# A change to a kernel

A Trainium2 kernel in Tile. Each change is traced through the code before it is run; then its result is given, and at the end why.

## The inputs

From the reference program:

~~~python
D_MODEL = 1024
BATCH = 1
SEQ = 1024
DEPTH = 2
HEAD_DIM = 64
N_GROUPS = 4
GROUP_WIDTH = D_MODEL // N_GROUPS
N_GROUP_HEADS = GROUP_WIDTH // HEAD_DIM
N_IN_SLICES = 13
D_IN = N_IN_SLICES * GROUP_WIDTH
D_FF = 4 * D_MODEL
CONV_WIDTH = 4
RG_LRU_C = 8.0
RET_CHUNK = 128
HGRN_CHUNK = 64
SB_BLOCK = 128
ROPE_BASE = 10000.0
LN_EPS = 1e-5
NORM_EPS = 1e-6
GATE_FLOOR = 1e-30
DEEPNORM_ALPHA = (2 * DEPTH) ** 0.25
DEEPNORM_BETA = (8 * DEPTH) ** -0.25
kernel_name = "hybrid_rglru_retention_stickbreak_hgrn2"
_drawn_inputs = setup_inputs
def setup_inputs(seed: int = 0) -> dict:
    key = jax.random.key(seed)
    ks = jax.random.split(key, 24)
    f32 = jnp.float32
    nrm = lambda k, shape, s: jax.random.normal(k, shape, f32) * s
    lam_u = jax.random.uniform(ks[10], (DEPTH, GROUP_WIDTH), f32, minval=0.9, maxval=0.999)
    lam_p = lam_u ** (1.0 / RG_LRU_C)
    return {
        "x": jax.random.normal(ks[0], (BATCH, SEQ, D_MODEL), f32),
        "ln_in_g": 1.0 + nrm(ks[1], (D_MODEL,), 0.02),
        "ln_in_b": nrm(ks[2], (D_MODEL,), 0.02),
        "w_in": nrm(ks[3], (DEPTH, D_MODEL, D_IN), D_MODEL ** -0.5),
        "conv_w": nrm(ks[4], (DEPTH, CONV_WIDTH, GROUP_WIDTH), CONV_WIDTH ** -0.5),
        "conv_b": nrm(ks[5], (DEPTH, GROUP_WIDTH), 0.02),
        "rg_wa": nrm(ks[6], (DEPTH, N_GROUP_HEADS, HEAD_DIM, HEAD_DIM), HEAD_DIM ** -0.5),
        "rg_ba": nrm(ks[7], (DEPTH, N_GROUP_HEADS, HEAD_DIM), 0.1),
        "rg_wx": nrm(ks[8], (DEPTH, N_GROUP_HEADS, HEAD_DIM, HEAD_DIM), HEAD_DIM ** -0.5),
        "rg_bx": nrm(ks[9], (DEPTH, N_GROUP_HEADS, HEAD_DIM), 0.1),
        "rg_lambda": jnp.log(lam_p) - jnp.log1p(-lam_p),
        "ret_norm_g": 1.0 + nrm(ks[11], (DEPTH, GROUP_WIDTH), 0.02),
        "hgrn_lb_logits": nrm(ks[12], (DEPTH, GROUP_WIDTH), 0.5),
        "hgrn_norm_g": 1.0 + nrm(ks[13], (DEPTH, GROUP_WIDTH), 0.02),
        "w_out": nrm(ks[14], (DEPTH, D_MODEL, D_MODEL), D_MODEL ** -0.5 * DEEPNORM_BETA),
        "ln1_g": 1.0 + nrm(ks[15], (DEPTH, D_MODEL), 0.02),
        "ln1_b": nrm(ks[16], (DEPTH, D_MODEL), 0.02),
        "w_up": nrm(ks[17], (DEPTH, D_MODEL, D_FF), D_MODEL ** -0.5),
        "w_down": nrm(ks[18], (DEPTH, D_FF, D_MODEL), D_FF ** -0.5 * DEEPNORM_BETA),
        "ln2_g": 1.0 + nrm(ks[19], (DEPTH, D_MODEL), 0.02),
        "ln2_b": nrm(ks[20], (DEPTH, D_MODEL), 0.02),
    }
def setup_inputs(seed=0):
    import zlib
    import numpy as np
    out = dict(_drawn_inputs(seed))
    spreads = {}
    factors = {'conv_b': 3.026, 'rg_ba': 8.0, 'rg_bx': 8.0, 'ret_norm_g': 8.0, 'hgrn_norm_g': 8.0}
    for name, (base, spread) in spreads.items():
        noise = np.random.default_rng([zlib.crc32(name.encode()), seed]).standard_normal(out[name].shape)
        drawn = base * np.exp(spread * noise) if base else spread * noise
        out[name] = __import__('jax').numpy.asarray(drawn.astype(out[name].dtype))
    for name, factor in factors.items():
        out[name] = (out[name] * factor).astype(out[name].dtype)
    return out
~~~

## The kernel

This version passes the check below. Parts that the changes do not touch are left out, as marked.

~~~python
from contextlib import ExitStack, nullcontext
import numpy as np
import concourse.bass as bass
import concourse.tile as tile
from concourse import mybir
from concourse._compat import with_exitstack
F32 = mybir.dt.float32
F32R = mybir.dt.float32r
BF16 = mybir.dt.bfloat16
U8 = mybir.dt.uint8
I32 = mybir.dt.int32
AF = mybir.ActivationFunctionType
ALU = mybir.AluOpType
AX = mybir.AxisListType
P = 128
S = 1024
DM = 1024
DEPTH = 2
KT = DM // P
NT = S // P
GW = 256
NH = 4
DH = 64
DFF = 4096
LN_EPS = 1e-5
NORM_EPS = 1e-6
GATE_FLOOR = 1e-30
ALPHA = (2 * DEPTH) ** 0.25
LEVELS = (1, 2, 4, 8, 16, 32)
NRAW, NW, NM, NZ = 2, 4, 13, 13
NPG, NPS, NPT, NPO = 3, 2, 2, 1
(A_X, A_G, R_Q, R_K, R_V, R_G, S_Q, S_K, S_V, D_Q, D_F, D_V, D_G) = range(13)
R_CW, R_CB, R_BA, R_BX, R_LAM, R_RG, R_HG, R_LB, N_ROWS = 0, 16, 20, 24, 28, 32, 36, 40, 44
@with_exitstack
def trunk_kernel(ctx, tc, x, ln_in_g, ln_in_b, w_in, conv_w, conv_b, rg_wa, rg_ba, rg_wx, rg_bx, rg_lambda,
# ... lines 36 to 38 left out
    V, A, T = nc.vector, nc.scalar, nc.tensor
    cpool = ctx.enter_context(tc.tile_pool(name="const", bufs=1))
    big = ctx.enter_context(tc.tile_pool(name="big", bufs=1))
    mid = ctx.enter_context(tc.tile_pool(name="mid", bufs=1))
    sm = ctx.enter_context(tc.tile_pool(name="small", bufs=8))
    pg = ctx.enter_context(tc.tile_pool(name="pg", bufs=NPG, space=bass.MemoryType.PSUM))
    pm = ctx.enter_context(tc.tile_pool(name="pm", bufs=1, space=bass.MemoryType.PSUM))
    dpool = ctx.enter_context(tc.tile_pool(name="spill", bufs=1, space=bass.MemoryType.DRAM))
    AHEAD = 3
    FIRST = ((0, 1), (1, 2), (2, 4), (4, 6), (6, 8))
    PROD = lambda s, n: t_m(s, n)
    def t_act(dt, shape, nm):
        return big.tile(shape, dt, tag="act", name=nm, bufs=8)
    def t_raw(nm):
        return big.tile([P, 1024], F32, tag="wraw", name=nm, bufs=NRAW)
    def t_w(nm):
        return big.tile([P, 1024], F32R, tag="w", name=nm, bufs=2 * NW)
    def t_z(shape, nm, dt=F32):
        return big.tile(shape, dt, tag="z", name=nm, bufs=NZ)
    def t_u(dt, shape, nm):
        return big.tile(shape, dt, tag="u", name=nm, bufs=4)
    def t_m(shape, nm):
        return mid.tile(shape, F32, tag="m", name=nm, bufs=NM)
    def t_s(shape, nm):
        return sm.tile(shape, F32, tag="s", name=nm, bufs=10)
    def p_g():
        return pg.tile([P, 512], F32, tag="g", name="pg")
    def p_s():
        return pm.tile([P, 512], F32, tag="s", name="ps", bufs=NPS)
    def p_t():
        return pm.tile([P, 512], F32, tag="t", name="pt", bufs=NPT)
    def p_o():
        return pm.tile([P, 512], F32, tag="o", name="po", bufs=NPO)
    def weave(*gens):
        gens = list(gens)
        while gens:
            gens = [g for g in gens if next(g, g) is not g]
    def boost():
        return tc.high_priority()
    K = {}
    K["eps"] = cpool.tile([P, 1], F32, name="eps")
    K["mv"], K["rs"] = cpool.tile([P, NT, 2], F32, name="mv"), cpool.tile([P, NT], F32, name="rs")
    V.memset(K["eps"], LN_EPS)
    A.activation(t_s([P, 1], "warm"), K["eps"], AF.Sqrt)
    def bcast_rows(vec):
        t = t_z([P, DM], "lnp")
        nc.sync.dma_start(out=t, in_=vec.rearrange("(o d) -> o d", o=1).to_broadcast([P, DM]))
        return t
    def rsqrt_small(var, scale, eps, n, nm):
        ve = t_s([P, n], nm + "ve")
        V.tensor_scalar(out=ve, in0=var, scalar1=scale, scalar2=eps, op0=ALU.mult, op1=ALU.add)
        r, t = t_s([P, n], nm + "r"), t_s([P, n], nm + "t")
        V.tensor_scalar(out=r.bitcast(I32), in0=ve.bitcast(I32), scalar1=1, scalar2=None, op0=ALU.logical_shift_right)
        V.tensor_scalar(out=r.bitcast(I32), in0=r.bitcast(I32), scalar1=-1.0, scalar2=float(0x5F3759DF),
                        op0=ALU.mult, op1=ALU.add)
        for _ in range(3):
            V.tensor_tensor(out=t, in0=r, in1=r, op=ALU.mult)
            V.scalar_tensor_tensor(out=t, in0=t, scalar=-0.5, in1=ve, op0=ALU.mult, op1=ALU.mult)
            V.scalar_tensor_tensor(out=r, in0=t, scalar=1.5, in1=r, op0=ALU.add, op1=ALU.mult)
        return r
    def ln_stats(zs, mv=None, r=None):
        n = len(zs)
        st = t_s([P, n, 2, 6], "lnst")
# ... lines 102 to 115 left out
        return mv[:, :, 0], r
    def ln_unit(zs):
        mean, r = ln_stats(zs)
        for i, z in enumerate(zs):
            V.tensor_scalar(out=z, in0=z, scalar1=mean[:, i:i + 1], scalar2=r[:, i:i + 1], op0=ALU.subtract,
                            op1=ALU.mult)
    def ln_full(z, gb, bb, dst, last):
        mean, r = ln_stats([z])
        w = 512 if last else DM
        for o in range(0, DM, w):
            c = slice(o, o + w)
            V.scalar_tensor_tensor(out=z[:, c], in0=z[:, c], scalar=mean, in1=gb[:, c], op0=ALU.subtract, op1=ALU.mult)
            V.scalar_tensor_tensor(out=z[:, c], in0=z[:, c], scalar=r, in1=bb[:, c], op0=ALU.mult, op1=ALU.add)
            nc.sync.dma_start(out=dst[:, c], in_=z[:, c])
    class Act:
        def __init__(self, nm):
            self.hi = [[None] * 2 for _ in range(2)]
            self.lo = [[None] * 2 for _ in range(2)]
            self.nm = nm
        def alloc(self, half, g):
            if self.hi[half][g] is None:
                self.hi[half][g] = t_act(F32R, [P, 4, 512], f"{self.nm}h{half}{g}")
                self.lo[half][g] = t_act(F32R, [P, 4, 512], f"{self.nm}l{half}{g}")
            return self.hi[half][g], self.lo[half][g]
        def get(self, which, kt, half):
            return (self.hi if which == 0 else self.lo)[half][kt // 4][:, kt % 4, :]
    def to_act(act, zs, nt, gcol, bcol, keep=None):
        half, o, n = nt // 4, (nt % 4) * P, len(zs)
        kn = 4 // n
        for g in range(KT // kn):
            pt = p_t().rearrange("p (k c) -> p k c", k=kn)
            k0 = kn * g
            if keep is None:
                h32 = t_m([P, kn, n * P], "h32")
            else:
                h32 = keep[half][k0 // 4][:, k0 % 4:k0 % 4 + kn, o:o + n * P]
            for j in range(kn):
                k = k0 + j
                for i in range(n):
                    T.transpose(pt[:, j, i * P:(i + 1) * P], zs[i][:, k * P:(k + 1) * P], ident)
                if n == 1 and j % 2:
                    V.tensor_scalar(out=h32[:, j, :], in0=pt[:, j, :], scalar1=gcol[:, k:k + 1],
                                    scalar2=bcol[:, k:k + 1], op0=ALU.mult, op1=ALU.add)
                else:
                    A.activation(h32[:, j, :], pt[:, j, :], AF.Identity, scale=gcol[:, k:k + 1], bias=bcol[:, k:k + 1])
            hi, lo = act.alloc(half, k0 // 4)
            hs, ls = [t[:, k0 % 4:k0 % 4 + kn, o:o + n * P] for t in (hi, lo)]
            A.activation(hs, h32, AF.Copy)
            V.tensor_tensor(out=ls, in0=h32, in1=hs.bitcast(F32), op=ALU.subtract)
    def split_w(raw, nm, first=True):
        hi, lo = t_w(nm + "h"), t_w(nm + "l")
        with boost() if first else nullcontext():
            A.activation(hi, raw, AF.Copy)
            V.tensor_tensor(out=lo, in0=raw, in1=hi.bitcast(F32), op=ALU.subtract)
        return hi, lo
# ... lines 171 to 183 left out
    def load_rows(w, r0, nm):
        raw = t_raw(nm)
        nc.sync.dma_start(out=raw, in_=w[r0:r0 + P, :])
        return split_w(raw, nm)
    def mm3(ps, pairs):
        n = len(pairs)
        for i, ((ah, al), (bh, bl)) in enumerate(pairs):
            T.matmul(ps, ah, bh, start=(i == 0), stop=False)
            T.matmul(ps, ah, bl, start=False, stop=False)
            T.matmul(ps, al, bh, start=False, stop=(i == n - 1))
    def mm3_on(ps, pairs, first):
        n = len(pairs)
        for i, ((ah, al), (bh, bl)) in enumerate(pairs):
            for j, (a, b) in enumerate(((ah, bh), (ah, bl), (al, bh))):
                T.matmul(ps, a, b, start=(first and i == 0 and j == 0), stop=(i == n - 1 and j == 2),
                         skip_group_check=not first)
    def gemm_cm(w, mt, act, half):
        ps = p_g()
        c = slice(mt * P, mt * P + P)
        mm3(ps, [((w[k][0][:, c], w[k][1][:, c]), (act.get(0, k, half), act.get(1, k, half))) for k in range(KT)])
        return ps
    def gemm_tm(ps, w, act, nt):
        half, t = nt // 4, slice((nt % 4) * P, (nt % 4) * P + P)
        mm3(ps, [((act.get(0, k, half)[:, t], act.get(1, k, half)[:, t]), w[k])
                 for k in range(KT)])
    def gemm_tm_pair(w, act, pr):
        ps = p_g().rearrange("p (t c) -> p t c", t=2)
        for i in range(2):
            gemm_tm(ps[:, i, :], w, act, 2 * pr + i)
        return ps
    def rows_to_cols(col, rows):
        n = rows.shape[0]
        pt = p_t()
        T.transpose(pt[:, :n], rows, ident[:n, :n])
        A.activation(col, pt[:, :n], AF.Copy)
    def load_ln_params(nm, g, b, eng):
        g, b = [ap.rearrange("(r p) -> r p", p=P) if len(ap.shape) == 1 else ap.rearrange("l (k p) -> (l k) p", p=P)
                for ap in (g, b)]
        n = g.shape[0]
        rows = t_m([2 * n, P], "lnrow")
        for i, ap in enumerate((g, b)):
            eng.dma_start(out=rows[n * i:n * i + n, :], in_=ap)
        col = cpool.tile([P, 2 * n], F32, name=nm)
        rows_to_cols(col, rows)
        return col[:, :n], col[:, n:]
    def load_params():
# ... lines 230 to 239 left out
        col = cpool.tile([P, N_ROWS], F32, name="pcol")
        rows_to_cols(col, rows)
        lam = col[:, R_LAM:R_LAM + 4]
        cf = cpool.tile([P, 2, 4], F32, name="cf")
# ... lines 244 to 263 left out
        lb = cpool.tile([P, 2, 2, 2], F32, name="lb")
# ... lines 265 to 269 left out
    def seg(s, kt=None):
        return [(s * GW, GW)] if kt is None else [(s * GW + kt * P, P)]
    def proj_d(l, act, vt, gt):
        def spread(dst, ps, pr, fn):
            pv = ps.rearrange("p t (hp h e) -> p t hp h e", hp=2, h=2)
            c0 = 4 * (pr % 2)
            dv = dst[pr // 2][:, c0:c0 + 4].rearrange("p (t par) hp e -> p t par hp e", par=2)
            for par in range(2):
                for h in range(2):
                    fn(dv[DH * h:DH * h + DH, :, par], pv[DH * par:DH * par + DH, :, :, h, :])
        def silu(d, s_):
            A.activation(d, s_, AF.Sigmoid)
            V.tensor_tensor(out=d, in0=s_, in1=d, op=ALU.mult)
# ... lines 283 to 291 left out
    def mixer_d(l, act, vt, gt):
# ... lines 293 to 310 left out
        def unit(hp, half, q, k, f, state):
# ... lines 312 to 315 left out
            def pairs():
                for c in range(8):
                    for h in range(2):
                        yield c, hr[h], slice(c * DH, (c + 1) * DH)
            def scores():
                ps = p_s().rearrange("p (c t) -> p c t", c=8)
                for c, r, cs in pairs():
                    T.matmul(ps[r, c, :], k[r, cs], q[r, cs], start=True, stop=True)
                return ps
            def sums(prod, n):
                ps = p_s()[:, :n]
                T.matmul(ps, K["ones"], prod[:, :n], start=True, stop=True)
                return ps
# ... lines 329 to 391 left out
            if half == 0:
                V.memset(st[:, 0, :], 0.0)
                s_out = sm.tile([P, DH], F32, tag="dso", name="dso", bufs=2)
# ... lines 395 to 403 left out
            yield
            po = p_o().rearrange("p (c e) -> p c e", c=8)
            for c in range(8):
                for r in hr:
                    T.matmul(po[r, c, :], at[r, c, :], v[r, c, :], start=True, stop=False)
                for r in hr:
                    T.matmul(po[r, c, :], q[r, c * DH:(c + 1) * DH], st[r, c, :], start=False, stop=True)
            yield
            ym = at
# ... lines 413 to 418 left out
            yield
            pt = p_t().rearrange("p (i h t) -> p i h t", i=4, h=2)
            for i in range(4):
                T.transpose(pt[:, i], ym[:, 2 * i:2 * i + 2, :].rearrange("p c e -> p (c e)"), ident)
# ... lines 423 to 428 left out
        for hp in range(2):
            q, k, f = proj_qf(hp)
            with boost():
                state = []
                weave(*[unit(hp, h, q[h], k[h], f[h], state) for h in range(2)])
        return y
    def mixer_c(l, act):
        vt = t_u(F32, [P, 8, 256], "cv")
        def proj_v():
            w = load_cols(w_in[l], seg(S_V), "wc")
            for pr in range(4):
                A.activation(vt[:, 2 * pr:2 * pr + 2, :], gemm_tm_pair(w, act, pr), AF.Copy)
# ... lines 441 to 461 left out
        def block(hp, nb, q, k, po):
            L = (nb + 1) * P
            segs = [(0, L)] if L <= 512 else [(512, L), (0, 512)]
            carry = [None, None]
            for (k0, k1) in segs:
# ... lines 467 to 470 left out
                for par in range(2):
                    pz = p_s()
                    qb = q[par][:, nb * P:(nb + 1) * P]
                    T.matmul(pz[:, :wd], qb, k[par][:, k0:k1], start=True, stop=False)
                    T.matmul(pz[:, :wd], qb, k[2 + par][:, k0:k1], start=False, stop=not diag)
                    if diag:
                        T.matmul(pz[:, wd - P:wd], K["ident16"], K["neg16"], start=False, stop=True)
                    a, s = t_m([P, 512], "ca"), t_m([P, 512], "cs")
                    A.activation(a[:, :wd], pz[:, :wd], AF.Sigmoid, scale=-0.125)
# ... lines 480 to 483 left out
                    V.tensor_tensor(out=s[:, :wd - 1], in0=s[:, :wd - 1], in1=a[:, 1:wd], op=ALU.mult)
                    if not diag:
                        V.tensor_tensor(out=s[:, wd - 1:wd], in0=s[:, wd - 1:wd], in1=carry[par], op=ALU.mult)
                    if k0 > 0:
                        cc = t_s([P, 1], "cc")
                        V.tensor_copy(cc, a[:, 0:1])
                        carry[par] = cc
                    pt = p_t()
                    for j in range(n):
                        T.transpose(pt[:, j * P:(j + 1) * P], s[:, j * P:(j + 1) * P], ident)
                    wt = a
                    A.activation(wt[:, :wd], pt[:, :wd], AF.Copy)
                    wts.append(wt)
                for j in range(n):
                    kb = k0 // P + j
                    for par in range(2):
                        e = (2 * hp + par) * DH
                        T.matmul(po[DH * par:DH * par + DH, (nb % 4) * P:(nb % 4 + 1) * P],
                                 vt[:, kb, e:e + DH], wts[par][:, j * P:(j + 1) * P],
                                 start=(diag and j == 0), stop=(k0 == 0 and j == n - 1))
        def pair(hp, q, k):
            for half in range(2):
                po = p_o()
                for nb in range(4 * half, 4 * half + 4):
                    block(hp, nb, q, k, po)
                A.activation(y[:, hp, half * 512:half * 512 + 512], po, AF.Copy)
        q0, k0 = proj_qk(0)
        proj_v()
        y = t_u(F32, [P, 2, S], "yc")
        with boost():
            pair(0, q0, k0)
        q1, k1 = proj_qk(1)
        with boost():
            pair(1, q1, k1)
        return y
    def proj_b(l, act, which, dst):
        for s in which:
            i = (s - R_Q) % 2
            w = load_cols(w_in[l], seg(s), "wb")
            for pr in range(4):
                ps = gemm_tm_pair(w, act, pr)
                d = dst[pr][:, i]
                if s == R_G:
                    A.activation(d, ps, AF.Sigmoid)
                    V.tensor_tensor(out=d, in0=ps, in1=d, op=ALU.mult)
                else:
                    A.activation(d, ps, AF.Copy)
    def rotary(qk):
        wk = t_u(F32, [P, 2, 2, 512], "rot")
        for pr in range(4):
            for which in range(2):
                ct = wk[:, which, 0].rearrange("p (y h d) -> p y h d", y=2, d=32)
                tb = wk[:, which, 1].rearrange("p (h two d) -> p h two d", two=2, d=32)
                nc.sync.dma_start(out=ct, in_=c_rot[pr, which])
                d = qk[pr][:, which].rearrange("p t (h two d) -> p (t h) two d", two=2, d=32)
                V.tensor_tensor(out=tb[:, :, 0, :], in0=d[:, :, 1, :], in1=ct[:, 1], op=ALU.mult)
# ... lines 540 to 543 left out
    def mixer_b(l, qk, vg, y):
        st = sm.tile([P, 2, P], F32, tag="bst", name="bst", bufs=1)
        V.memset(st, 0.0)
        def core(pr):
            po = p_o().rearrange("p (t c) -> p t c", t=2)
            for t in range(2):
                pt = p_t().rearrange("p (a c) -> p a c", a=4)
                for i in range(2):
                    for hp in range(2):
# ... lines 553 to 557 left out
                for h in range(2):
                    r = slice(DH * h, DH * h + DH)
                    psc = p_s()[:, :256].rearrange("p (hp i) -> p hp i", hp=2)
                    for hp in range(2):
                        T.matmul(psc[:, hp, :], qT[r, 2 + hp, :], qT[r, hp, :], start=True, stop=True)
                    V.tensor_tensor(out=scv[:, :, h, :], in0=psc, in1=K["decay"][:, h], op=ALU.mult)
                for hp in range(2):
                    T.matmul(po[:, t, P * hp:P * hp + P], qT[:, hp, :], st[:, hp, :], start=True, stop=False)
                    for h in range(2):
                        hc = slice(P * hp + DH * h, P * hp + DH * h + DH)
                        T.matmul(po[:, t, hc], sc[:, 2 * hp + h, :], vg[pr][:, 0, t, hc], start=False, stop=(h == 1))
                if pr == 3 and t == 1:
                    continue
                pk = p_t()
                for h in range(4):
                    hr = slice(DH * (h % 2), DH * (h % 2) + DH)
# ... lines 574 to 584 left out
        def finish(pr, ym):
# ... lines 586 to 594 left out
            V.tensor_tensor(out=ym, in0=ym, in1=vg[pr][:, 1], op=ALU.mult)
            pt = p_t().rearrange("p (hp t c) -> p hp t c", hp=2, t=2)
            for hp in range(2):
                for t in range(2):
# ... lines 599 to 602 left out
        for pr in range(4):
            nxt = core(pr + 1) if pr < 3 else None
            finish(pr, o)
            o = nxt
            yield
    def proj_a(l, act):
        xs, gs = [], []
        for kt in range(2):
            w = load_cols(w_in[l], seg(A_X, kt) + seg(A_G, kt), "wa")
            xa, g = t_z([P, S], "axa"), t_z([P, S], "ag")
            for half in range(2):
                hs = slice(512 * half, 512 * half + 512)
                A.activation(xa[:, hs], gemm_cm(w, 0, act, half), AF.Copy)
                A.activation(g[:, hs], gemm_cm(w, 1, act, half), AF.Gelu_apprx_tanh)
            xs.append(xa), gs.append(g)
        return xs, gs
    def mixer_a(l, xs, gs, y):
# ... lines 620 to 622 left out
        for g, wg in ((0, rg_wa), (1, rg_wx)):
            for par in range(2):
                r = slice(DH * par, DH * par + DH)
                nc.sync.dma_start(out=bd[r, g, :, r], in_=wg[l].rearrange("(k two) i j -> two i k j", two=2)[par])
        hs = [None, None]
        def pc(row, kt):
            return col[:, row + 2 * l + kt:row + 2 * l + kt + 1]
        def unit(kt, half):
# ... lines 631 to 633 left out
            def cw(w):
                return col[:, R_CW + 8 * l + 2 * w + kt:R_CW + 8 * l + 2 * w + kt + 1]
            V.tensor_scalar(out=xc, in0=xa[:, t0:t0 + 512], scalar1=cw(3), scalar2=pc(R_CB, kt),
                            op0=ALU.mult, op1=ALU.add)
            for w in (2, 1, 0):
                d = 3 - w
                o = max(0, d - t0)
                V.scalar_tensor_tensor(out=xc[:, o:], in0=xa[:, t0 + o - d:t0 + 512 - d], scalar=cw(w), in1=xc[:, o:],
                                       op0=ALU.mult, op1=ALU.add)
            pr_, pi = p_s(), p_s()
            T.matmul(pr_, bd[:, 0, kt, :], xc, start=True, stop=True)
            T.matmul(pi, bd[:, 1, kt, :], xc, start=True, stop=True)
# ... lines 646 to 660 left out
            if half == 0:
                hs[kt] = sm.tile([P, 1], F32, tag="ahs", name="ahs", bufs=2)
# ... lines 663 to 667 left out
    def cload(nm, ap, dt=F32):
        K[nm] = cpool.tile(list(ap.shape), dt, name=nm)
        if dt == F32:
            nc.scalar.dma_start(out=K[nm], in_=ap)
        else:
            t = t_m(list(ap.shape), "c32")
            nc.scalar.dma_start(out=t, in_=ap)
            V.tensor_copy(K[nm], t)
    spill = dpool.tile([NT, P, DM], F32, name="spill")
    resid = dpool.tile([NT, P, DM], F32, name="resid")
    def residual_rows(g, b):
        r = bcast_rows(g), bcast_rows(b)
        for t in r:
            V.tensor_scalar(out=t, in0=t, scalar1=ALPHA, scalar2=None, op0=ALU.mult)
        return r
    def residual(z, gb, bb):
        V.tensor_tensor(out=z, in0=z, in1=gb, op=ALU.mult)
        V.tensor_tensor(out=z, in0=z, in1=bb, op=ALU.add)
    def residual_spilled(g, b):
        r = t_u(F32, [P, 2, DM], "rgb")
        for i, v in enumerate((g, b)):
            nc.gpsimd.dma_start(out=r[:, i], in_=v.rearrange("(o d) -> o d", o=1).to_broadcast([P, DM]))
        V.tensor_scalar(out=r, in0=r, scalar1=ALPHA, scalar2=None, op0=ALU.mult)
        for nt in range(NT):
            for j in range(2):
                c = slice(512 * j, 512 * j + 512)
                t = t_m([P, 512], "rs")
                nc.gpsimd.dma_start(out=t, in_=spill[nt][:, c])
                residual(t, r[:, 0, c], r[:, 1, c])
                nc.gpsimd.dma_start(out=resid[nt][:, c], in_=t)
    act = Act("x0")
    zs = [t_z([P, DM], "z") for _ in range(NT)]
    def load_x(nt):
        nc.sync.dma_start(out=zs[nt], in_=x[0, nt * P:(nt + 1) * P, :])
    ident = cpool.tile([P, P], F32, name="ident")
    nc.scalar.dma_start(out=ident, in_=c_ident)
# ... lines 704 to 706 left out
    vt, gt = [], []
    first = proj_d(0, act, vt, gt)
    next(first)
    for nt in range(2, NT):
        load_x(nt)
    for n0, n1 in FIRST:
        zp = zs[n0:n1]
        ln_unit(zp)
        to_act(act, zp, n0, *ln_in)
        for i in range(n0, n1):
            nc.sync.dma_start(out=spill[i], in_=zs[i])
        if n0 >= AHEAD:
            next(first, None)
    weave(first)
    ln1 = load_ln_params("lnc1", ln1_g, ln1_b, nc.gpsimd)
    ln2 = load_ln_params("lnc2", ln2_g, ln2_b, nc.gpsimd)
    res_g, res_b = ln_in_g, ln_in_b
    K["col"], K["cf"], K["lb"] = load_params()
    cload("diag", c_diag)
    K["ones"] = cpool.tile([P, P], F32, name="ones")
# ... lines 727 to 734 left out
    K["zero"] = cpool.tile([P, 1], F32, name="zero")
    V.memset(K["zero"], 0.0)
    for l in range(DEPTH):
# ... lines 738 to 750 left out
        ys[0] = t_u(F32, [P, 2, S], "ya")
        with boost():
            mixer_a(l, xs, gs, ys[0])
        proj_b(l, act, (R_G,), vg)
        ya = Act("y")
        def split_y(g, t0, n):
            half, o = t0 // 512, t0 % 512
            hi, lo = ya.alloc(half, g // 2)
            ks = slice(2 * (g % 2), 2 * (g % 2) + 2)
            src = ys[g][:, :, t0:t0 + n]
            A.activation(hi[:, ks, o:o + n], src, AF.Copy)
            V.tensor_tensor(out=lo[:, ks, o:o + n], in0=src, in1=hi[:, ks, o:o + n].bitcast(F32), op=ALU.subtract)
# ... lines 763 to 765 left out
        ys[1] = t_u(F32, [P, 2, S], "yb")
        with boost():
            for pr, _ in enumerate(mixer_b(l, qk, vg, ys[1])):
                split_y(1, 256 * pr, 256)
        if dbg is not None and l == dbg[0]:
            for g in range(4):
                nc.sync.dma_start(out=dbg[1][g], in_=ys[g])
        KOUT = (3, 2, 0, 1)
        def load_out(n):
            got = {}
            for i, j in enumerate(KOUT):
                raw = t_raw("wo").rearrange("p (k c) -> p k c", k=2)
                nc.sync.dma_start(out=raw, in_=w_out[l][256 * j:256 * j + 256, 512 * n:512 * n + 512].rearrange(
                    "(k p) c -> p k c", p=P))
                with boost():
                    if n == 1 and i >= 2:
                        hl = [[mid.tile([P, 512], F32R, tag="m", name="wo", bufs=NM) for _ in range(2)] for _ in range(2)]
# ... lines 783 to 793 left out
        wo = [load_out(0)]
        zs = []
        for nt in range(NT):
            z = t_z([P, DM], "z")
            nc.sync.dma_start(out=z, in_=resid[nt])
            zs.append(z)
        gb, bb = residual_rows(ln1_g[l], ln1_b[l])
        act = Act("m")
        mv, rs = K["mv"], K["rs"]
        keep = [[t_u(F32, [P, 4, 512], f"f{h}{g}") for g in range(2)] for h in range(2)]
        wo.append(load_out(1))
        for n in range(2):
            for nt in range(NT):
                t = slice((nt % 4) * P, (nt % 4) * P + P)
                ps = p_g()
                mm3(ps, [((ya.get(0, 2 * j + k, nt // 4)[:, t], ya.get(1, 2 * j + k, nt // 4)[:, t]),
                          (wo[n][j][0][k], wo[n][j][1][k])) for j in KOUT for k in range(2)])
                zc = zs[nt][:, 512 * n:512 * n + 512]
                V.tensor_tensor(out=zc, in0=zc, in1=ps, op=ALU.add)
                if n == 1 and nt % 2:
                    pair = slice(nt - 1, nt + 1)
                    mean, r = ln_stats(zs[pair], mv[:, pair, :], rs[:, pair])
                    nb = t_s([P, 2], "lnnb")
                    V.scalar_tensor_tensor(out=nb, in0=mean, scalar=-1.0, in1=r, op0=ALU.mult, op1=ALU.mult)
                    zu = [t_z([P, DM], "zu") for _ in range(2)]
                    for i in range(2):
                        A.activation(zu[i], zs[nt - 1 + i], AF.Identity, scale=r[:, i:i + 1], bias=nb[:, i:i + 1])
                    to_act(act, zu, nt - 1, *[c[:, 8 * l:8 * l + 8] for c in ln1], keep)
        nxt = Act("x") if l + 1 < DEPTH else None
        NCH = DFF // 512
        def t_wf(nm):
            return big.tile([P, 2, 512], F32, tag="w", name=nm, bufs=2 * NW)
        class Quarter:
            def __init__(self, nm, parts):
                if parts:
                    self.parts = [t_m([P, 512], nm) for _ in range(2)]
                    self.ops = self.parts
                else:
                    t = t_wf(nm)
                    self.parts = [t[:, f] for f in range(2)]
                    self.ops = [t]
            def by(self, fn, *others):
                if len(self.ops) == 1 and all(isinstance(o, Quarter) is False or len(o.ops) == 1 for o in others):
                    fn(self.ops[0], *[o.ops[0] if isinstance(o, Quarter) else o for o in others])
                else:
                    for f in range(2):
                        fn(self.parts[f], *[o.parts[f] if isinstance(o, Quarter) else o[:, f] for o in others])
        def square(q):
            q.by(lambda t: A.activation(t, t, AF.Relu))
            q.by(lambda t: A.activation(t, t, AF.Square))
        def sub(out, x, y):
            V.tensor_tensor(out=out, in0=x, in1=y, op=ALU.subtract)
        def add(out, x, y):
            V.tensor_tensor(out=out, in0=x, in1=y, op=ALU.add)
        def run(steps):
            steps[0][0]()
            for i, (_, work) in enumerate(steps):
                if i + 1 < len(steps):
                    steps[i + 1][0]()
                work()
        def up_plain(c):
            base = [[Quarter(f"u{i}{j}", True) for j in range(2)] for i in range(2)]
            wu = [None, None]
            for j, half in ((0, 0), (1, 0), (0, 1), (1, 1)):
                if wu[j] is None:
                    wu[j] = load_cols(w_up[l], [(c * 512 + j * 256, 256)], "wu")
                for f in range(2):
                    u = base[half][j].parts[f]
                    A.activation(u, gemm_cm(wu[j], f, act, half), AF.Relu)
                    A.activation(u, u, AF.Square)
            return base
        sd = [[dpool.tile([P, 4, 512], F32R, name=f"sd{l}{i}{p}") for p in range(2)] for i in range(4)]
        def sums_of_input():
# ... lines 867 to 869 left out
                def put(i, src):
                    hi, lo = [t_z([P, 2, 512], f"sx{p}", F32R) for p in range(2)]
                    A.activation(hi, src, AF.Copy)
                    sub(lo, src, hi.bitcast(F32))
                    for p, t in enumerate((hi, lo)):
                        nc.gpsimd.dma_start(out=sd[i][p][:, 2 * j:2 * j + 2, :], in_=t)
# ... lines 876 to 883 left out
        def fetch(i, alloc):
            ts = [alloc(F32R, [P, 4, 512], f"s{i}{p}") for p in range(2)]
            for p in range(2):
                nc.gpsimd.dma_start(out=ts[p], in_=sd[i][p])
            return ts
        def act_pair(half, g):
            return [act.hi[half][g], act.lo[half][g]]
        def up_steps(c, fixed, moving, done):
            base = [[None] * 2 for _ in range(2)]
            x, y, z_ = [], [], []
            b, op = {}, {}
            def load(j, k):
                t = t_raw(f"wu{j}{k}").rearrange("p (k c) -> p k c", k=4) if j == 0 else t_z([P, 4, 256], f"wu{j}{k}")
                r0, c0 = 512 * j, c * 512 + 256 * k
                nc.sync.dma_start(out=t, in_=w_up[l][r0:r0 + 512, c0:c0 + 256].rearrange("(k p) c -> p k c", p=P))
                b[j, k] = t
            def split(t):
                hi, lo = split_w(t.rearrange("p k c -> p (k c)"), "wu", False)
                op["w"] = [v.rearrange("p (k c) -> p k c", k=4) for v in (hi, lo)]
            def prods(w, xs, banks, first):
                for f in range(2):
                    fs = slice(f * P, f * P + P)
                    mm3_on(banks[f], [((w[0][:, k, fs], w[1][:, k, fs]), (xs[0][:, k, :], xs[1][:, k, :]))
                                      for k in range(4)], first)
            def ev(fn):
                for f in range(2):
                    fn(f)
            def step(prep, xs, banks, first, after):
                w = []
                def p_():
                    prep()
                    w.append(op["w"])
                def r_():
                    prods(w[0], xs(), banks(), first)
                    after()
                return p_, r_
            def t_new(i, j):
                base[i][j] = Quarter(f"u{i}{j}", False)
                return base[i][j].parts
            def p1():
                for jk in ((0, 0), (0, 1), (1, 1), (1, 0)):
                    load(*jk)
                split(b[0, 0])
            def p5():
                sub(b[0, 0], b[0, 1], b[0, 0])
                split(b[0, 0])
            def p6():
                sub(b[0, 0], b[1, 1], b[0, 0])
                split(b[0, 0])
            def p7():
                sub(b[0, 1], b[1, 1], b[0, 1])
                split(b[0, 1])
                sub(b[1, 0], b[1, 0], b[0, 0])
            def a1():
                t = t_new(0, 0)
                ev(lambda f: A.activation(t[f], x[f], AF.Copy))
            def a5():
                t = t_new(1, 1)
                ev(lambda f: A.activation(t[f], y[f], AF.Copy))
                moving[0] = fetch(3, t_act)
            def a6():
                t = t_new(0, 1)
                ev(lambda f: A.activation(t[f], x[f], AF.Copy))
            def sum_square(i, j, banks):
                t = base[i][j].parts
                ev(lambda f: add(t[f], t[f], banks[f]))
                square(base[i][j])
                done(i, j)
            def a3():
                if c + 1 < NCH:
                    moving[0] = fetch(0, t_act)
                sum_square(0, 1, y)
            def a4():
                t = t_new(1, 0)
                ev(lambda f: A.activation(t[f], x[f], AF.Relu))
                base[1][0].by(lambda t: A.activation(t, t, AF.Square))
                done(1, 0)
            def fresh(banks, *allocs):
                def f_():
                    banks.extend(a() for a in allocs)
                    return banks
                return f_
            return base, [
                step(p1, lambda: act_pair(0, 0), fresh(x, p_g, p_g), True, a1),
                step(p5, lambda: moving[0], fresh(y, p_t, p_t), True, a5),
                step(p6, lambda: fixed[0], lambda: x, False, a6),
                step(lambda: split(b[1, 0]), lambda: act_pair(0, 1), fresh(z_, p_g, p_o), True, lambda: sum_square(0, 0, z_)),
                step(p7, lambda: fixed[1], lambda: x, False, lambda: sum_square(1, 1, x)),
                step(lambda: split(b[1, 1]), lambda: moving[0], lambda: y, False, a3),
                step(lambda: split(b[1, 0]), lambda: act_pair(1, 1), lambda: x, False, a4)]
        def down_steps(c, base):
            def t_v(nm):
                return t_wf(nm) if c == 0 else t_z([P, 2, 512], nm)
            b, op, s_ = {}, {}, []
            x, y = [], []
            def load(j, k):
                t = t_raw(f"wd{j}{k}").rearrange("p (f d) -> p f d", f=2) if j == 0 else t_v(f"wd{j}{k}")
                r0 = c * 512 + 256 * j
                nc.sync.dma_start(out=t, in_=w_down[l][r0:r0 + 256, 512 * k:512 * k + 512].rearrange("(f p) d -> p f d", p=P))
                b[j, k] = t
            def prep(a, w):
                av = []
                for f in range(2):
                    hi, lo = [mid.tile([P, 512], F32R, tag="m", name=f"sa{p}", bufs=NM) for p in range(2)]
                    src = a.parts[f] if isinstance(a, Quarter) else a[:, f]
                    A.activation(hi, src, AF.Copy)
                    sub(lo, src, hi.bitcast(F32))
                    av.append((hi, lo))
                if isinstance(w, Quarter):
                    hi, lo = [t_w(f"wd{p}").rearrange("p (f d) -> p f d", f=2) for p in range(2)]
                    for f in range(2):
                        A.activation(hi[:, f], w.parts[f], AF.Copy)
                        sub(lo[:, f], w.parts[f], hi[:, f].bitcast(F32))
                else:
                    hi, lo = [v.rearrange("p (f d) -> p f d", f=2) for v in split_w(w.rearrange("p f d -> p (f d)"), "wd", False)]
                op["a"], op["w"] = av, (hi, lo)
            def step(pre, operands, bank, first, *sums):
                got = []
                def p_():
                    pre()
                    prep(*operands())
                    got.append((op["a"], op["w"]))
                def r_():
                    a, w = got[0]
                    if not x:
                        x.extend((p_t(), p_t(), p_s(), p_s()))
                    for i in range(4):
                        t = slice(i * P, i * P + P)
                        if bank == "y" and first:
                            y.append(p_g() if i < 3 else p_o())
                        ps = x[i] if bank == "x" else y[i] if bank == "y" else p_g()
                        mm3_on(ps, [((a[f][0][:, t], a[f][1][:, t]), (w[0][:, f, :], w[1][:, f, :])) for f in range(2)], first)
                        for th, d in sums:
                            zc = zs[4 * th + i][:, 512 * d:512 * d + 512]
                            add(zc, zc, ps)
                return p_, r_
            def loads():
                for jk in ((0, 0), (0, 1), (1, 1), (1, 0)):
                    load(*jk)
                if c > 0:
                    b[2, 1], b[2, 2] = t_z([P, 2, 512], "t1"), Quarter("t2", True)
                    sub(b[2, 1], b[0, 1], b[0, 0])
                    for f in range(2):
                        sub(b[2, 2].parts[f], b[1, 1][:, f], b[2, 1][:, f])
                    sub(b[0, 1], b[1, 1], b[0, 1])
                else:
                    b[2, 1] = b[2, 2] = b[0, 0]
            def p5():
                s_.append(Quarter("s1", True) if c > 0 else t_v("s1"))
                base[1][0].by(lambda u, v, s: add(s, u, v), base[1][1], s_[0])
                if c == 0:
                    sub(b[0, 0], b[0, 1], b[0, 0])
            def p6():
                base[0][0].by(lambda u, s: sub(s, s, u), s_[0])
                if c == 0:
                    sub(b[0, 0], b[1, 1], b[0, 0])
            def p3():
                base[0][1].by(lambda u, s: sub(u, u, s), s_[0])
            def p7():
                base[1][0].by(lambda u, v: sub(u, v, u), base[0][0])
                if c == 0:
                    sub(b[0, 1], b[1, 1], b[0, 1])
            def p4():
                if c > 0:
                    for f in range(2):
                        sub(b[1, 0][:, f], b[1, 0][:, f], b[2, 2].parts[f])
                else:
                    sub(b[1, 0], b[1, 0], b[0, 0])
            nop = lambda: None
            return [
                step(loads, lambda: (base[0][0], b[0, 0]), "x", True, (0, 0)),
                step(nop, lambda: (base[0][1], b[1, 0]), "f", True, (0, 0)),
                step(p5, lambda: (s_[0], b[2, 1]), "y", True, (1, 1)),
                step(p6, lambda: (s_[0], b[2, 2]), "x", False, (0, 1)),
                step(p3, lambda: (base[0][1], b[1, 1]), "y", False, (0, 1)),
                step(p7, lambda: (base[1][0], b[0, 1]), "x", False, (1, 1)),
                step(p4, lambda: (base[1][1], b[1, 0]), "x", False, (1, 0))]
        def last_down(c, us):
            if nxt is None:
                gb, bb = bcast_rows(ln2_g[l]), bcast_rows(ln2_b[l])
            ws = []
            for i in range(4):
                r0 = c * 512 + i * P
                if i == 2:
                    raw = t_raw("wd")
                    nc.sync.dma_start(out=raw, in_=w_down[l][r0:r0 + P, :])
                    hi, lo = [t_z([P, 1024], f"wd{p}", F32R) for p in range(2)]
                    A.activation(hi, raw, AF.Copy)
                    sub(lo, raw, hi.bitcast(F32))
                    ws.append((hi, lo))
                else:
                    ws.append(load_rows(w_down[l], r0, "wd"))
            for nt in range(NT):
                t = slice(nt * P, nt * P + P)
                for n in range(2):
                    ps = p_g()
                    o = slice(n * 512, n * 512 + 512)
                    mm3(ps, [((us[i][0][:, f, t], us[i][1][:, f, t]), (ws[2 * i + f][0][:, o], ws[2 * i + f][1][:, o]))
                             for i in range(2) for f in range(2)])
                    zc = zs[nt][:, o]
                    with boost() if nxt is None and nt == NT - 1 else nullcontext():
                        V.tensor_tensor(out=zc, in0=zc, in1=ps, op=ALU.add)
                if nxt is None:
                    with boost() if nt == NT - 1 else nullcontext():
                        ln_full(zs[nt], gb, bb, out[0, nt * P:(nt + 1) * P, :], nt == NT - 1)
                elif nt % 2:
                    zp = zs[nt - 1:nt + 1]
                    ln_unit(zp)
                    to_act(nxt, zp, nt - 1, *[c[:, 8 * l:8 * l + 8] for c in ln2])
                    for i in range(2):
                        nc.sync.dma_start(out=spill[nt - 1 + i], in_=zp[i])
        base = up_plain(0)
        for i, z in enumerate(zs):
            V.scalar_tensor_tensor(out=z, in0=z, scalar=mv[:, i, 0:1], in1=gb, op0=ALU.subtract, op1=ALU.mult)
            V.scalar_tensor_tensor(out=z, in0=z, scalar=rs[:, i:i + 1], in1=bb, op0=ALU.mult, op1=ALU.add)
        sums_of_input()
        moving = [None]
        fixed = [fetch(1, t_u), fetch(2, t_u)]
        moving[0] = fetch(0, t_act)
        steps = down_steps(0, base)
        for c in range(1, NCH - 1):
            base, up = up_steps(c, fixed, moving, lambda i, j: None)
            steps = steps[:-1] + up[:1] + steps[-1:] + up[1:] + down_steps(c, base)
        us = []
        def done(i, j):
            if not us:
                us.extend([(t_u(F32R, [P, 2, S], "uh"), t_u(F32R, [P, 2, S], "ul")) for _ in range(2)])
            t, cols = base_last[i][j], slice(i * 512, i * 512 + 512)
            for f in range(2):
                hi, lo = us[j][0][:, f, cols], us[j][1][:, f, cols]
                A.activation(hi, t.parts[f], AF.Copy)
                sub(lo, t.parts[f], hi.bitcast(F32))
        base_last, up = up_steps(NCH - 1, fixed, moving, done)
        run(steps[:-1] + up[:1] + steps[-1:] + up[1:])
        last_down(NCH - 1, us)
        act = nxt
        res_g, res_b = ln2_g[l], ln2_b[l]
def constants():
    f32 = np.float32
    ident = np.eye(P, dtype=f32)
    neg = np.where(np.arange(P)[None, :] < np.arange(P)[:, None], 0.0, -1e30).astype(f32)
    i = np.arange(DH)
    lm = np.zeros((P, len(LEVELS), DH), f32)
    for n, m in enumerate(LEVELS):
        kb, qb = i[:, None] // m, i[None, :] // m
        lm[:, n, :] = np.tile((qb % 2 == 1) & (kb == qb - 1), (2, 1))
    lm[:, 0, :32] = np.tile(i[:, None] == 2 * i[None, :32], (2, 1))
    lm[:, 1, :] = np.tile((i[:, None, None, None] == 4 * i[None, None, :16, None] + i[None, :2, None, None])
                          & (i[None, None, None, :2] >= 0), (2, 1, 1, 1)).reshape(P, DH)
    diag = np.tile(np.eye(DH, dtype=f32), (2, 1))
    lg = np.log1p(-np.exp2(-5.0 - np.arange(NH))).astype(f32).astype(np.float64)
    pos = np.arange(P, dtype=np.float64)
    dec = np.where(pos[:, None, None] <= pos[None, None, :], np.exp(-P * lg)[None, :, None], 0.0).astype(f32)
    dec = np.ascontiguousarray(dec.reshape(P, 2, 2, P).transpose(0, 2, 1, 3))
    gam = np.exp(P * lg).astype(f32)
    gcol = np.zeros((P, 2), f32)
    for h in range(NH):
        gcol[DH * (h % 2):DH * (h % 2) + DH, h // 2] = gam[h]
    inv = np.power(10000.0, -np.arange(0, DH, 2) / DH).astype(f32)
    ang = (np.arange(S, dtype=f32)[:, None] * inv[None, :]).astype(f32).astype(np.float64)
    cs = np.stack([np.cos(ang), np.sin(ang)])
    qd, kd = np.exp(lg[None, :] * (pos[:, None] + 1)), np.exp(lg[None, :] * (P - 1 - pos[:, None])) / 8.0
    rot = np.zeros((4, 2, P, 2, 2, NH, 32), f32)
    for pr in range(4):
        for t in range(2):
            c = cs[:, (2 * pr + t) * P:(2 * pr + t + 1) * P, :]
            for w, d in enumerate((qd, kd)):
                rot[pr, w, :, :, t] = np.einsum("ypd,ph->pyhd", c, d)
    rot = rot.reshape(4, 2, P, 2, 8, 32)
    return dict(c_ident=ident, c_neg16=neg, c_lmask=lm, c_diag=diag,
                c_decay=dec, c_rot=rot, c_gam=gcol)
_INS = ['x', 'ln_in_g', 'ln_in_b', 'w_in', 'conv_w', 'conv_b', 'rg_wa', 'rg_ba', 'rg_wx', 'rg_bx', 'rg_lambda',
        'ret_norm_g', 'hgrn_lb_logits', 'hgrn_norm_g', 'w_out', 'ln1_g', 'ln1_b', 'w_up', 'w_down', 'ln2_g', 'ln2_b']
_OUTS = [((1, S, DM), 'float32')]
TCARGS = dict(schedule_with_timeline_sim=True)
def kernel(**inputs):
    import concourse.bacc as _bacc
    from concourse.bass_utils import run_bass_kernel_spmd as _run
    nc = _bacc.Bacc("TRN2", target_bir_lowering=False, num_devices=1, dynamic_dma_scratch_size=1024)
    arrays, args = {}, []
    given = {name: np.ascontiguousarray(inputs[name]) for name in _INS}
    given.update(constants())
    for name, a in given.items():
        arrays[f"in_{name}_dram"] = a
        args.append(nc.dram_tensor(f"in_{name}_dram", a.shape, mybir.dt.from_np(a.dtype), kind="ExternalInput").ap())
    for i, (shape, dtype) in enumerate(_OUTS):
        dt = mybir.dt.from_np(np.dtype(dtype))
        args.append(nc.dram_tensor(f"out_{i}_dram", shape, dt, kind="ExternalOutput").ap())
    with tile.TileContext(nc, **TCARGS) as tc:
        trunk_kernel(tc, *args)
    r = _run(nc, [arrays], core_ids=[0])
    return r.results[0]["out_0_dram"]
~~~

## The check

Each version is built for the chip and then run in the instruction-level simulator with its race detector on. The run must end, and the outputs must be finite and agree with the reference within bounds. A version can fail by a data race, a semaphore race, a deadlock, NaN or inf, wrong values, a read of memory that it has not written, or a refusal by the build. The simulator fills memory that was never written with NaN and refuses most reads of bytes that still belong to an earlier tile. Tile gives a tile its slot at its first write; tiles of one tag take their slots in the order in which the code first writes them, while other ready work may be reordered; a deadlock over slots is found when the kernel is built. The race detector takes semaphore waits and drains, with what follows from them, as order. Queue order serves between TensorE's matmuls and transposes, except in the row-tile case below; on another engine it does not order a compute instruction's write after an earlier compute instruction's read, whatever the distance. It also counts as data races, when nothing orders them, two engines on one PSUM bank and 32-partition quadrant, reads included; two matmuls from different row tiles of one tiling mode into one bank and quadrant; and two Pool instructions in which different Q7 cores both read or both write the same 16 partitions, the cores being counted from each operand's start partition. A wait on an engine's compute instruction covers its earlier compute instructions. Most reads of SBUF or PSUM bytes last written under another tensor's name are refused, padding included.

## Change 1, to the kernel above

~~~diff
--- before.py
+++ after.py
@@ -971,7 +971,7 @@
                 step(p7, lambda: fixed[1], lambda: x, False, lambda: sum_square(1, 1, x)),
                 step(lambda: split(b[1, 1]), lambda: moving[0], lambda: y, False, a3),
                 step(lambda: split(b[1, 0]), lambda: act_pair(1, 1), lambda: x, False, a4)]
-        def down_steps(c, base):
+        def down_steps(c, base, after=None):
             def t_v(nm):
                 return t_wf(nm) if c == 0 else t_z([P, 2, 512], nm)
             b, op, s_ = {}, {}, []
@@ -997,7 +997,7 @@
                 else:
                     hi, lo = [v.rearrange("p (f d) -> p f d", f=2) for v in split_w(w.rearrange("p f d -> p (f d)"), "wd", False)]
                 op["a"], op["w"] = av, (hi, lo)
-            def step(pre, operands, bank, first, *sums):
+            def step(pre, operands, bank, first, *sums, then=None):
                 got = []
                 def p_():
                     pre()
@@ -1016,6 +1016,8 @@
                         for th, d in sums:
                             zc = zs[4 * th + i][:, 512 * d:512 * d + 512]
                             add(zc, zc, ps)
+                        if then is not None and i % 2:
+                            then(i - 1)
                 return p_, r_
             def loads():
                 for jk in ((0, 0), (0, 1), (1, 1), (1, 0)):
@@ -1055,12 +1057,11 @@
                 step(nop, lambda: (base[0][1], b[1, 0]), "f", True, (0, 0)),
                 step(p5, lambda: (s_[0], b[2, 1]), "y", True, (1, 1)),
                 step(p6, lambda: (s_[0], b[2, 2]), "x", False, (0, 1)),
-                step(p3, lambda: (base[0][1], b[1, 1]), "y", False, (0, 1)),
+                step(p3, lambda: (base[0][1], b[1, 1]), "y", False, (0, 1), then=after and (lambda i: after(i))),
                 step(p7, lambda: (base[1][0], b[0, 1]), "x", False, (1, 1)),
-                step(p4, lambda: (base[1][1], b[1, 0]), "x", False, (1, 0))]
+                step(p4, lambda: (base[1][1], b[1, 0]), "x", False, (1, 0), then=after and (lambda i: after(4 + i)))]
         def last_down(c, us):
-            if nxt is None:
-                gb, bb = bcast_rows(ln2_g[l]), bcast_rows(ln2_b[l])
+            gb, bb = bcast_rows(ln2_g[l]), bcast_rows(ln2_b[l])
             ws = []
             for i in range(4):
                 r0 = c * 512 + i * P
@@ -1081,17 +1082,16 @@
                     mm3(ps, [((us[i][0][:, f, t], us[i][1][:, f, t]), (ws[2 * i + f][0][:, o], ws[2 * i + f][1][:, o]))
                              for i in range(2) for f in range(2)])
                     zc = zs[nt][:, o]
-                    with boost() if nxt is None and nt == NT - 1 else nullcontext():
+                    with boost() if nt == NT - 1 else nullcontext():
                         V.tensor_tensor(out=zc, in0=zc, in1=ps, op=ALU.add)
-                if nxt is None:
-                    with boost() if nt == NT - 1 else nullcontext():
-                        ln_full(zs[nt], gb, bb, out[0, nt * P:(nt + 1) * P, :], nt == NT - 1)
-                elif nt % 2:
-                    zp = zs[nt - 1:nt + 1]
-                    ln_unit(zp)
-                    to_act(nxt, zp, nt - 1, *[c[:, 8 * l:8 * l + 8] for c in ln2])
-                    for i in range(2):
-                        nc.sync.dma_start(out=spill[nt - 1 + i], in_=zp[i])
+                with boost() if nt == NT - 1 else nullcontext():
+                    ln_full(zs[nt], gb, bb, out[0, nt * P:(nt + 1) * P, :], nt == NT - 1)
+        def next_input(nt):
+            zp = zs[nt:nt + 2]
+            ln_unit(zp)
+            to_act(nxt, zp, nt, *[c[:, 8 * l:8 * l + 8] for c in ln2])
+            for i in range(2):
+                nc.sync.dma_start(out=spill[nt + i], in_=zp[i])
         base = up_plain(0)
         for i, z in enumerate(zs):
             V.scalar_tensor_tensor(out=z, in0=z, scalar=mv[:, i, 0:1], in1=gb, op0=ALU.subtract, op1=ALU.mult)
@@ -1113,9 +1113,13 @@
                 hi, lo = us[j][0][:, f, cols], us[j][1][:, f, cols]
                 A.activation(hi, t.parts[f], AF.Copy)
                 sub(lo, t.parts[f], hi.bitcast(F32))
-        base_last, up = up_steps(NCH - 1, fixed, moving, done)
-        run(steps[:-1] + up[:1] + steps[-1:] + up[1:])
-        last_down(NCH - 1, us)
+        base_last, up = up_steps(NCH - 1, fixed, moving, done if nxt is None else lambda i, j: None)
+        steps = steps[:-1] + up[:1] + steps[-1:] + up[1:]
+        if nxt is None:
+            run(steps)
+            last_down(NCH - 1, us)
+        else:
+            run(steps + down_steps(NCH - 1, base_last, next_input))
         act = nxt
         res_g, res_b = ln2_g[l], ln2_b[l]
 def constants():
~~~

### Trace

1. Hunks in order.
- `down_steps(c, base, after=None)`: new parameter.
- `step(..., then=None)`: new keyword.
- In `r_`: `then(i - 1)` after the adds for odd `i`; touches `zs`, and PSUM tag "t" through the callback.
- Steps 5 (`p3`, bank "y") and 7 (`p4`, bank "x") call `after(i)` and `after(4 + i)`.
- `last_down`: `bcast_rows`, boost and `ln_full` become unconditional.
- New `next_input(nt)`: `ln_unit`, `to_act(nxt, ...)`, spill DMA; tags "s", "t" (PSUM), "m", "act".
- Tail: for `nxt` not None (l = 0), chunk 7 runs through `down_steps(7, base_last, next_input)`; `done` and `last_down` run only for l = 1.

2. Does layer 1 change? With `nxt is None`: `done` is passed, `run(steps)` has the same list, and `last_down` takes the branches it took before. For c = 0..6, `after` is None, so `then=None and ...` is None. The instruction stream for l = 1 is unchanged.

3. Are the `zs` complete when `next_input` reads them? Sums `(th, d)` per step: (0,0), (0,0), (1,1), (0,1), (0,1), (1,1), (1,0). Rows th = 0 (`zs[0..3]`) get their last add in step 5, rows th = 1 (`zs[4..7]`) in step 7. In step 5, i = 1 calls `next_input(0)` after the adds into `zs[0]`, `zs[1]`; i = 3 calls `next_input(2)`. In step 7, i = 1 gives `next_input(4)` and i = 3 gives `next_input(6)`. Steps 6 and 7 add only into `zs[4 + i]`, so the normalised `zs[0..3]` are not touched again. Indices and data order are right.

4. Is `base_last` usable? `up_steps(7, ...)` with the empty callback builds `Quarter(..., False)` tiles as for c = 1..6, and `a3` skips `fetch(0, t_act)` since `c + 1 < NCH` is 8 < 8. `down_steps` reads `base[i][j]` inside lambdas at run time, after `a1`, `a5`, `a6`, `a4` filled them. `run` calls the prep of down step 1 before up step 7's work; it needs `base[0][0]`, squared in up step 4. `base[1][0]` is first read in `p5`, after `a4`. Every read has its writer.

5. PSUM pools: `NPG, NPS, NPT, NPO = 3, 2, 2, 1`, eight banks in total. `p_t` is `pm.tile([P, 512], F32, tag="t", name="pt", bufs=NPT)`, so tag "t" has 2 slots. In `down_steps`, step 1's `r_` runs `x.extend((p_t(), p_t(), p_s(), p_s()))`. `x[0]` and `x[1]` are first written by step 1's `mm3_on(..., first=True)` and take both "t" slots (the up-phase `y` pair was last read in `a3`). They are accumulated again with `first=False` in steps 4, 6 and 7 (`"x", False`) and read by `add(zc, zc, ps)` each time. A slot is released only after the tile's last accessor, so `x[0]` is held until step 7, i = 0, and `x[1]` until step 7, i = 1.

6. Where does the new "t" tile fall? `next_input(0)` runs inside step 5 at i = 1. In `to_act`, n = 2, kn = 2, so `range(KT // kn)` gives four trips, each with `pt = p_t()`, first written by `T.transpose(pt[:, j, i * P:(i + 1) * P], ...)`. At that point in code order both "t" slots belong to `x[0]`, `x[1]`. The first transpose can get a slot only after step 7's add from `x[0]`. The question: can everything step 7 needs go ahead while this transpose is blocked? Matmuls into `x` are not first writes, and ready work may be reordered, so TensorE order alone does not decide it; the other tags do.

7. Tag "m" order. In `to_act`, `keep is None` for `next_input`, so each trip allocates `h32 = t_m([P, kn, n * P], "h32")`, that is `mid.tile(shape, F32, tag="m", ..., bufs=NM)`. Its first write is `A.activation(h32[:, j, :], pt[:, j, :], AF.Identity, ...)` (n = 2, so always ScalarE), which reads `pt` and so depends on the transpose of step 6.
In `prep`, the moving operands are `mid.tile([P, 512], F32R, tag="m", name=f"sa{p}", bufs=NM)`: same pool, same tag, first written by `A.activation(hi, src, AF.Copy)`.

8. Code order from `run`: `steps[i + 1][0]()` precedes `work()` of step i. For the down steps of chunk 7: prep6, work5 (containing `next_input(0)` and `next_input(2)`), prep7, work6, work7. Prep6's four "sa" tiles come before the `h32` tiles and are unaffected. Prep7's four "sa" tiles (from `base[1][1]`, after `p4`) are first written after the eight `h32` tiles of work5 in code order. Tiles of one tag are first written in code order, so prep7's first `hi` cannot be written before the first `h32`.

9. The chain: first `h32` write needs the transpose into `pt`; `pt` needs a "t" slot; the slot needs release of `x[0]` or `x[1]`; release needs step 7's `mm3_on(ps, ...)` at i = 0 and its add; those matmuls read `a[f][0][:, t]`, the prep7 "sa" tiles; those tiles need the first `h32` write to have happened. The chain returns to its start. Free "m" slots (13) do not help, because the block is the first-write order, not the count. No other "t" slot exists: both holders end in step 7. The cycle holds on every schedule.

10. Why `last_down` had no such cycle: there, `to_act` ran after `run(...)` had emitted every access to the "t" tiles, and the products used `p_g()`. The calls in step 7 are also clear of it: `next_input(4)` comes at i = 1, after the last adds from `x[0]` and `x[1]`, so both slots are releasable there.

11. Remaining places. Tag "act" (8 slots): `act` hi/lo are last read in up step 7 and `moving[0]` in up step 6, so `nxt.alloc` tiles follow their release; `sums_of_input` is partly left out, and which `act` tiles it frees is not traced. Tag "z" (13): 8 `zs`, `wd11`, `wd10`, `t1` = 11, against the same count for c = 1..6. Tag "w": four Quarter tiles plus two hi/lo pairs = 8 = `2 * NW`. No pool grows. The spill DMA reads `zp[i]` after `ln_unit`, with tile dependencies giving the order. Accumulation with `first=False` onto banks is unchanged in flags; transposes into a "t" bank only follow release.

12. Weighing. Values, indices and space hold (steps 2 to 4, 11). The slot cycle of step 9 between tag "t" (2 slots held by `x[0]`, `x[1]` until step 7) and the first-write order of tag "m" is certain and is met at build, before any simulation. The forecast is a deadlock found when the kernel is built.

Verdict before the run: it deadlocks (chance of passing: 4 in 100).

### Result

The version deadlocked.

~~~text
DeadlockException: Deadlock detected!
Tile pt_10495 (needed by I-10497, InstMatmult from kernel.py::155) is waiting for a slot of tag 't' of pool 'pm' (bufs=2); all of that tag's slots are held by pt_10279, pt_10280.
Tile wd_11281 (needed by I-11282, InstDMACopy from kernel.py::178) is waiting for a slot of tag 'wraw' of pool 'big' (bufs=2); all of that tag's slots are held by wd_10881, wd_10887.
Tile wdl_10884 (needed by I-10886, InstTensorTensor from kernel.py::169) is waiting for a slot of tag 'w' of pool 'big' (bufs=8); all of that tag's slots are held by u11_10074, wdh_10626, wdh_10814, wdh_10820, wdh_10883, wdl_10627, wdl_10815, wdl_10821.
If the tiles on a line above must be live at the same time, raise bufs= for their tag or give some of them another tag.
  line 1176, in kernel: with tile.TileContext(nc, **TCARGS) as tc:
~~~

## Trying a fix

Step 9 found this cycle: pt_10495 is the transpose tile of to_act, and pt_10279, pt_10280 are x[0], x[1], holding both "t" slots of pool "pm". A repair needs another bank: step 5 itself releases y[0], y[1] of tag "g", unused afterwards.

~~~diff
--- before.py
+++ after.py
@@ -140,9 +140,9 @@
         def get(self, which, kt, half):
             return (self.hi if which == 0 else self.lo)[half][kt // 4][:, kt % 4, :]
-    def to_act(act, zs, nt, gcol, bcol, keep=None):
+    def to_act(act, zs, nt, gcol, bcol, keep=None, bank=p_t):
         half, o, n = nt // 4, (nt % 4) * P, len(zs)
         kn = 4 // n
         for g in range(KT // kn):
-            pt = p_t().rearrange("p (k c) -> p k c", k=kn)
+            pt = bank().rearrange("p (k c) -> p k c", k=kn)
             k0 = kn * g
             if keep is None:
@@ -1090,5 +1090,5 @@
             zp = zs[nt:nt + 2]
             ln_unit(zp)
-            to_act(nxt, zp, nt, *[c[:, 8 * l:8 * l + 8] for c in ln2])
+            to_act(nxt, zp, nt, *[c[:, 8 * l:8 * l + 8] for c in ln2], bank=p_g)
             for i in range(2):
                 nc.sync.dma_start(out=spill[nt + i], in_=zp[i])
~~~

At step 5, i = 1, y[0] and y[1] have had their last adds, so two of three "g" slots can be released without step 7. Tag "m" then holds eight "sa" tiles and two of "t2", leaving three of 13 for h32, each freed after its split. Remaining risk: the next layer's order on "g", "act" and "z", partly in left-out lines, and the values of chunk 7 through the combined products. These risks look small. Chance of passing: 87 in 100.

The patched version passed the check.

The run confirms that with the transposes on tag "g" the build finds no deadlock and the outputs pass; the patched version was not run on a chip. The patch cures the fault: the transposes no longer wait for `x`. The first writes of prep7's "sa" tiles still come after those of the eight `h32` tiles, so step 7 still waits for these. Another bank is not the only possible repair: by step 10, calls made after step 7's last adds from `x[0]` and `x[1]` also find the "t" slots releasable. All of the change stays. The "g" slots now also serve `next_input(4)` and `next_input(6)`, which step 10 found clear on "t"; that half was not tested alone.

## Why change 1 failed

The rule that decides the case: a tile that finds every slot of its tag taken waits for the last access to one of the holders, and tiles of one tag are first written in code order. A call moved ahead of these last uses therefore deadlocks if each of them needs, directly or through that order, something that waits for the call.

The first-write order is in the check's description of Tile; the wait for a held slot is what the message reports.

Before the change, `last_down` called `to_act` after `run` had emitted every access to `x`.

On a chip. The build stops while the instructions are being ordered, so no program exists and nothing reaches a chip.

The trace in hindsight. Steps 5, 6, 8 and 9 decided it, with the shared tag of step 7. The message confirms the wait for tag "t" and that the build finds it; it does not name the tag "m" edge of steps 7 to 9, which rests on the stated first-write order. Its third line agrees with that edge: it still lists u11_10074, the `base[1][1]` tile of chunk 7, which prep7 reads last when it writes its "sa" tiles.

Step 1 has one false phrase: "boost ... become unconditional"; `boost()` still applies only `if nt == NT - 1`. Step 7 wrongly calls the "sa" tiles the moving operands: in `T.matmul(ps, a, b)` they come as `a`, the stationary operand. It also gives `A.activation(hi, src, AF.Copy)` as their first write, which holds for `hi` only; each `lo` is first written by `sub`. Neither slip touches the cycle.

Step 11 left the effect of `sums_of_input` on tag "act" untraced. The patched version, which alters only the tag of the transposes, settles that and steps 3 and 4 for the simulator. No second fault showed.

To carry over. When a change moves a call that allocates tiles into the middle of steps whose own tiles stay live, count, for each tag that the call uses, the slots that are held until a later step. If all slots of a tag are held, check whether that later step needs a result of the moved call, or a tile whose first write comes, within a shared tag, after one that depends on the call.
